# A change to a kernel

A Trainium2 kernel in raw Bass. Each change is traced through the code before it is run; then its result is given, and at the end why.

## The inputs

From the reference program:

~~~python
D_MODEL = 1024
BATCH = 1
SEQ = 1024
DEPTH = 1
CONV_CH = D_MODEL // 2
CONV_WIDTH = 31
N_HEADS = 8
HEAD_DIM = 64
ATTN_WIDTH = N_HEADS * HEAD_DIM
D_FF = ((8 * D_MODEL // 3 + 255) // 256) * 256
Q_BLOCK = 128
EPS = 1e-6
COL_SIZES = (2 * CONV_CH,
             ATTN_WIDTH,
             ATTN_WIDTH,
             ATTN_WIDTH,
             N_HEADS,
             D_MODEL,
             D_MODEL)
IN_COLS = sum(COL_SIZES)
COL_SPLITS = tuple(int(s) for s in np.cumsum(COL_SIZES)[:-1])
CTX_LEN = 256
GRID_W = 64
ATTN_HEADS = 4
ATTN_HEAD_DIM = 64
ATTN_V_DIM = 2 * ATTN_HEAD_DIM
ATTN_QK_W = ATTN_HEADS * 2 * ATTN_HEAD_DIM
ATTN_V_W = ATTN_HEADS * ATTN_V_DIM
CONV_W = 512
CONV_K = 3
MIX_W = ATTN_V_W + CONV_W
PROJ_W = 2 * ATTN_QK_W + ATTN_V_W + 3 * CONV_W
ROPE_BASE = 10000.0
ROT_AXIS = ATTN_HEAD_DIM // 2
N_EXPERTS = 16
CAP_FACTOR = 2
D_EXPERT = 1024
_drawn_inputs = setup_inputs
def setup_inputs(seed=0):
    out = dict(first_inputs(seed))
    for name, value in second_inputs(seed + 1).items():
        if name != "x":
            out[name + "_2"] = value
    return out
def setup_inputs(seed=0):
    import zlib
    import numpy as np
    out = dict(_drawn_inputs(seed))
    spreads = {}
    factors = {'g_conv_ln': 3.253,
     'b_conv_ln': 3.644,
     'g_q': 5.788,
     'g_k': 4.73,
     'norm_post_ffn_2': 4.774,
     'lambda_q1_2': 3.608,
     'lambda_q2_2': 8.0,
     'lambda_k2_2': 8.0,
     'subln_g_2': 5.965}
    for name, (base, spread) in spreads.items():
        noise = np.random.default_rng([zlib.crc32(name.encode()), seed]).standard_normal(out[name].shape)
        drawn = base * np.exp(spread * noise) if base else spread * noise
        out[name] = __import__('jax').numpy.asarray(drawn.astype(out[name].dtype))
    for name, factor in factors.items():
        out[name] = (out[name] * factor).astype(out[name].dtype)
    return out
~~~

## The kernel

This version passes the check below. Parts that the changes do not touch are left out, as marked.

~~~python
from contextlib import ExitStack
import numpy as np
import concourse.bass as bass
from concourse import mybir
ALU = mybir.AluOpType
ACT = mybir.ActivationFunctionType
F32 = mybir.dt.float32
F32R = mybir.dt.float32r
U32 = mybir.dt.uint32
AX = mybir.AxisListType
P = 128
S = 1024
D = 1024
# ... lines 14 to 21 left out
HALVES = (slice(0, 512), slice(512, 1024))
SHARED = (
# ... lines 24 to 28 left out
    (("at_pv", 64), ("ya_mm", 16), ("res_k", 3), ("md_T", 1), ("cx_T", 8), ("kc_mm", 4), ("n3_T", 16),
     ("a2_qk0", 32)),
    (("at_oT", 32), ("ln_sum", 2), ("ln_var", 2), ("yc_mm", 16), ("res_mm", 52), ("vc_mm", 4), ("qk2_mm", 16),
# ... lines 32 to 39 left out
    (("at_exp", 64), ("ga", 16), ("gb", 16), ("ms_hi", 8), ("res_sq", 40), ("n3_hi", 16), ("c2_u", 8),
# ... lines 41 to 50 left out
    (("n1_lo", 16), ("glu", 8), ("fg_two", 1), ("fg_d", 11), ("taps", 124), ("ln_add", 6), ("ln_ms", 2),
# ... lines 52 to 59 left out
    (("ln_mul", 8), ("os_lo", 4), ("cn_lo", 8), ("mg_y", 16), ("n2_hat", 2), ("ffm", 4),
# ... lines 61 to 74 left out
        self.items, self.done, self.slot, self.before, self.landed = [], [], [], [], []
        self.per_raw, self.made_hi, self.made_lo = [0] * len(raw), 0, 0
    def add(self, pieces, done):
        r = len(self.items) % len(self.raw)
        self.per_raw[r] += 16 * len(pieces)
        self.landed.append(self.per_raw[r])
        self.items.append(pieces)
        self.done.append(done)
# ... lines 83 to 92 left out
class Kernel:
# ... lines 94 to 101 left out
    def sem(self, name, count=None):
        chain = self.chain.get(name, ((name, 0),))
        first = chain[0][0]
        if first not in self.sems:
            self.sems[first] = self.ctx.enter_context(self.nc.semaphore(first))
        if count is None:
            return self.sems[first]
        before = [n for n, _ in chain].index(name)
        return self.sems[first], sum(c for _, c in chain[:before]) + count
# ... lines 111 to 131 left out
    def memory(self):
# ... lines 133 to 138 left out
        self.ps = self.ctx.enter_context(nc.psum_tensor("ps", [P, 8, 512], F32))
# ... lines 140 to 180 left out
        self.CNh = [self.r((100, 193, 197, 165)[ct], 1024) for ct in range(4)]
        self.CNl = [self.r(137 + 4 * ct, 1024) for ct in range(4)]
# ... lines 183 to 194 left out
                   "T3": [(piece(k, 0), piece(k, 1)) for k in range(4)],
                   "T4": [(piece(k, 2), piece(k, 3)) for k in range(4)]}
        self.snap1, self.snap16, self.snap165 = f(128, 512), [f(130, 512), f(132, 512)], f(134, 512)
        self.S1 = [f(136, 512), f(138, 512)]
        self.fraw = [[f(32 + 4 * k + 2, 512) for k in range(4)], [f(4 * k + 2, 512) for k in range(4)]]
        self.fraw_first = [f(o, 512) for o in (140, 161, 142, 163)]
        self.araw = [f(153 + 2 * j, 512) for j in range(4)]
        self.asum = [[f(o, 512) for o in (165, 161)], [f(o, 512) for o in (167, 163)]]
        self.arow = [self.misc[32 * r:32 * r + 1, o:o + 512] for r in range(2)]
        self.mrow = [f(137, P), f(137.5, P)]
        self.modT = m(32)
        self.mg, self.mgc = m(8), m(8)
        self.iC = [m(1), m(1)]
        self.xc = [f(96 + 4 * j, D) for j in range(2)]
        self.XC = self.pair(137, 145, 8, CTX)
        self.cx_tmp = [f(104, 256), f(168, 256)]
        self.K2c, self.V2c = f(193, 4, CTX), f(197, 2, 512)
        self.XN = self.pair(0, 32, 8, 1024)
        self.xn_tmp = [f(96 + 2 * j, 512) for j in range(4)]
        self.Q2, self.K2, self.V2 = f(64, 4, 1024), f(105, 4, 1024), f(121, 8, 512)
        self.COS, self.SIN, self.rot = f(137, 1024), f(141, 1024), m(P)
        self.QR, self.QS = [f(96 + 4 * j, 1024) for j in range(2)], [f(80 + 4 * j, 1024) for j in range(2)]
        self.turn_sign = m(1)
        places = (dict(Q=(80, 84), K=(88, 93), L=(98, 153), C=(102, 157)),
                  dict(Q=(137, 141), K=(145, 158), L=(163, 68), C=(167, 151.5)))
        widths = dict(Q=1024, K=1280, L=1024, C=256)
        self.stacks = [{x: [self.r(o, widths[x]) for o in at[x]] for x in at} for at in places]
        self.CV, self.u2 = [f(o, 1024) for o in (137, 141, 145, 105)], f(165, 1024)
        self.MX = self.pair(0, 32, 8, 1024)
        self.PA = [[f(168 + 5 * j, 1280) for j in range(3)], [f(188 - 5 * j, 1280) for j in range(2)]]
        self.PTa, self.PTb = [f(64, 8, P), f(105, 8, P)], [f(103, 2, P), f(104, 2, P)]
        self.OM2, self.SQ2 = [f(150 + 0.5 * j, P) for j in range(2)], f(151, P)
        self.lams, self.lt, self.lamc = f(103, 256), f(104, 128), m(8)
        pairs = lambda n: [[m(1), m(1)] for _ in range(n)]
        self.m8, self.s8, self.r8 = pairs(3), pairs(3), pairs(3)
        self.sub_ss, self.subg = [m(1), m(1)], m(2)
        self.Xt = [f(121 + 4 * i, D) for i in range(8)]
        self.G1, self.MG2, self.SH2, self.G2 = f(96, D), f(117, D), f(100, D), f(117, D)
        self.wr, self.anti = f(104, 8, NE), f(104.5, P)
        self.tmp4, self.junk4 = f(64, D), f(113, D)
        self.scr4 = [f(o, D) for o in (68, 72, 76)]
        self.mst = [m(2), m(2)]
        self.XM = [f(o, 8, P) for o in (105, 109)]
        self.affT, self.affW = f(105, 512), f(107, 512)
        self.mx8 = self.row_parts[0][:, 0:8]
        self.wrm = self.row_parts[1].rearrange("p (a b) -> p a b", a=8)
        self.lg = self.misc[:, o + 2 * P:o + 3 * P].rearrange("p (a b) -> p a b", a=8)
        self.shift_sums, self.shift_logits = self.modT[:, 0:NE], self.modT[:, NE:2 * NE]
        self.ix8, self.top, self.ixf = f(65, P).bitcast(U32), f(65.5, P), f(66, P)
        self.AB, self.mge, self.dif = f(66.5, 64), f(67, NE), f(67.25, NE)
        self.gT, self.iT = m(NE), m(NE).bitcast(U32)
        self.XS, self.YS, self.HID = f(96, D), f(100, D), f(113, D)
        self.XST = [self.pair(64, 68, 8, P), self.pair(105, 109, 8, P)]
        self.HIT = self.pair(72, 76, 8, P)
        self.last_x, self.fjunk = f(64, D), [f(68, D), self.YS]
    def col(self, name, i):
        return self.colsA[:, self.where[name] + i:self.where[name] + i + 1]
    def shift(self, c0, f):
        return self.modT[:, c0 + f:c0 + f + 1]
    def streams(self):
        a, self.strips_done = self.a, 0
        tall = lambda name: a[name][0].rearrange("(c p) n -> p c n", p=P)
        ws = self.ws = Stream("w", [157, 161, 153], 1024)
        w_in = tall("w_in")
        strip = lambda t, c, n=P: [(8, n, t[:, :, c:c + n])]
        for mt in range(4):
            ws.add(strip(w_in, 512 + mt * P), ("glu_mm", 4 * mt + 2))
            ws.add(strip(w_in, mt * P), ("glu_mm", 4 * mt + 4))
        ws.add(strip(w_in, 2560, 8), ("fg_mm", 2))
        self.i_pj = len(ws.items)
        for g in range(4):
            for h in range(2):
                for q in range(3):
                    c = 1024 + q * 512 + g * P
                    ws.add([(4, P, w_in[:, 4 * h:4 * h + 4, c:c + P])], (("pj_half", "pj_mm")[h], 8 * (g + 1)))
        self.i_ga = len(ws.items)
        for mt in range(8):
            ws.add(strip(w_in, 2568 + mt * P), ("ga_mm", 2 * (mt + 1)))
        wco, wao = tall("w_conv_out"), tall("w_attn_out")
        self.i_mg = len(ws.items)
# ... lines 275 to 281 stand in the diff
        self.out_items(wout, 0, 8)
        wfi, wfo = tall("w_ffn_in"), tall("w_ffn_out")
        self.i_gate, self.i_up = [], []
        for f, (gate, up) in enumerate(((138, 140), (134, 136))):
            self.i_gate.append(len(ws.items))
            ws.add(strip(wfi, f * P), ("sm", gate))
            self.i_up.append(len(ws.items))
            ws.add(strip(wfi, FF + f * P), ("sm", up))
        self.i_w2 = len(ws.items)
        by_pair = wfo.rearrange("p (m two) n -> p m two n", two=2)
        sums = self.ffo_dram.rearrange("(m p) (b n) -> p m b n", p=P, b=4)
        for u in range(42):
            name, ms = self.DOWN[u // 6][1], self.down_rows(u)
            src = sums[:, ms, int(name[1]), :] if name[0] == "T" else by_pair[:, ms, int(name[1]), HALVES[int(name[2])]]
            ws.add([(ms.stop - ms.start, 512, src)], self.DOWN_DONE(u))
        w2 = tall("w_in_2")
        self.i_kc = len(ws.items)
        for mt in range(4):
            ws.add(strip(w2, 512 + mt * P), ("kc_mm", mt + 1))
        vhalf = lambda q, k: [(4, 256, w2[:, k:k + 4, 1024 + q * 256:1024 + (q + 1) * 256])]
        for q in range(2):
            for k in (0, 4):
                ws.add(vhalf(q, k), ("vc_mm", 2 * (q + 1)))
        self.i_qk = len(ws.items)
        for n in range(8):
            ws.add(strip(w2, n * P), ("qk2_mm", 2 * (n + 1)))
        for q in range(2):
            for k in (0, 4):
                ws.add(vhalf(q, k), ("v2_mm", 8 * (q + 1)))
        self.i_cv = len(ws.items)
        for ct in range(4):
            for n, o in enumerate((2048, 2560, 1536)):
                ws.add(strip(w2, o + ct * P), ("cv2_mm", 6 * ct + 2 * n + 2))
        self.parts = self.r(169, 3, 2048)
        last = self.r(193, 2048)
        both = [self.parts[:, s, :] for s in (1, 2, 0)] + [last]
        ws.hi, ws.lo = [b[:, 0:1024] for b in both], [b[:, 1024:2048] for b in both]
        for s in range(3):
            for h in range(2):
                ws.hi.append(self.parts[:, s, h * 512:(h + 1) * 512])
                ws.lo.append(self.parts[:, s, 1024 + h * 512:1024 + (h + 1) * 512])
        ws.place(self.weight_slots(), [(2 * s, 2 * s + 1) for s in (1, 2, 0, 3)] + [(c,) for c in range(6)])
        ws.raw = [self.f(o, 1024) for o in ws.raw]
        wo = self.wo = Stream("o", [72, 76, 109, 113, 117], 1024)
        wo2 = tall("w_out_2")
        for k in range(8):
            wo.add([(1, 1024, wo2[:, k:k + 1, :])], None)
        wo.place(range(8), [(c,) for c in range(8)])
        wo.hi = [self.r(o, 2048)[:, 0:1024] for o in (80, 88, 153, 185, 161, 169, 177, 193)]
        wo.lo = [self.r(o, 2048)[:, 1024:2048] for o in (80, 88, 153, 185, 161, 169, 177, 193)]
        wo.raw = [self.f(o, 1024) for o in wo.raw]
        es = self.es = Stream("e", [153, 161, 169, 177, 185, 193, 80, 88], 2048)
        for kind, e in self.PHASES:
            w = a[f"w_{kind}_2"][0, e].rearrange("(c p) n -> p c n", p=P)
            for j in range(4):
                es.add([(2, 1024, w[:, 2 * j:2 * j + 2, :])], ("ex_mm", len(es.items) + 1))
        es.place([i % 4 for i in range(len(es.items))], [(c,) for c in range(4)])
        es.hi = [self.r(o, 4096)[:, 0:2048] for o in (32, 48, 0, 16)]
        es.lo = [self.r(o, 4096)[:, 2048:4096] for o in (32, 48, 0, 16)]
        es.raw = [self.f(o, 2048) for o in es.raw]
        self.F = [es.raw[i // 2][:, i % 2 * D:(i % 2 + 1) * D] for i in range(NT)]
    OUT_BLOCKS = [[(0, 512), (512, 256), (768, 256)]]
    def out_base(self, s):
        return 8 * sum(len(b) for b in self.OUT_BLOCKS[:s])
    def out_items(self, w, f0, nk):
        s = len(self.i_out)
        self.i_out.append([])
        for b, (c0, n) in enumerate(self.OUT_BLOCKS[s]):
            if n == 512:
                cuts = {8: (0, 2, 4, 6, 8), 6: (0, 2, 4, 6), 5: (0, 1, 3, 5)}[nk]
            else:
                cuts = (0, (nk + 1) // 2, nk)
            items = []
            for k0, k1 in zip(cuts, cuts[1:]):
                items.append((len(self.ws.items), k0, k1))
                done = "res_mm", self.out_base(s) + 8 * (b + 1)
                if n == 512 and k1 < nk:
                    self.strips_done += 1
                    done = "res_k", self.strips_done
                self.ws.add([(k1 - k0, n, w[:, f0 + k0:f0 + k1, c0:c0 + n])], done)
# ... lines 362 to 426 left out
    def mm3(self, o, left, right, start, stop):
        self.mm(o, left[0], right[0], start, False)
        self.mm(o, left[0], right[1], False, False)
        return self.mm(o, left[1], right[0], False, stop)
    def sp_front(self):
        sp, a, sem = self.sp, self.a, self.sem
# ... lines 433 to 449 left out
        pool, sem = self.pool, self.sem
# ... lines 451 to 484 left out
        pool, sem = self.pool, self.sem
# ... lines 486 to 508 left out
        act, a, sem = self.act, self.a, self.sem
# ... lines 510 to 517 left out
        act, sem = self.act, self.sem
# ... lines 519 to 546 left out
        dve, sem, ps = self.dve, self.sem, self.ps
# ... lines 548 to 584 left out
        pe, sem, ps, ident = self.pe, self.sem, self.ps, self.ident
# ... lines 586 to 604 left out
        pe, sem = self.pe, self.sem
# ... lines 606 to 613 left out
    def pe_glu(self):
        pe, sem = self.pe, self.sem
        for mt in range(4):
            for part in range(2):
                (w,) = self.operand(self.ws, 2 * mt + part)
                for hf in range(2):
# ... lines 620 to 628 left out
                    for k in range(8):
                        if n < 2:
                            pe.wait_ge(*sem("n1_lo", 8 * n + k + 1))
                        t = self.mm3(self.ps[:, n % 8, :], (w[0][:, k], w[1][:, k]),
# ... lines 633 to 639 left out
        pe, sem, ps, ident = self.pe, self.sem, self.ps, self.ident
# ... lines 641 to 645 left out
        for mt in range(4):
# ... lines 647 to 654 left out
        for mt in range(4):
# ... lines 656 to 669 left out
        pe, sem, ps = self.pe, self.sem, self.ps
        self.operand(self.ws, 8)
        both = self.ws.hi[self.ws.slot[8]][:, 0:P].rearrange("p (k n) -> p k n", k=8)
        for hf in range(2):
# ... lines 674 to 679 left out
        pe, sem, ps = self.pe, self.sem, self.ps
# ... lines 681 to 687 left out
        act, sem = self.act, self.sem
# ... lines 689 to 691 left out
        for hf in range(2):
# ... lines 693 to 700 left out
        dve, sem = self.dve, self.sem
# ... lines 702 to 721 left out
    def dve_taps(self, n):
        dve, sem = self.dve, self.sem
        for k in range(self.taps, min(self.taps + n, 124)):
            tap, ct = k // 4, k % 4
            wc = self.colsB[:, (30 - tap) * 4 + ct:(30 - tap) * 4 + ct + 1]
            if tap == 0:
                dve.wait_ge(*sem("glu", 8))
                dve.wait_ge(*sem("cols", 3))
                for j in range(2):
                    dve.wait_ge(*sem(f"t_out{j}", 64))
                dve.tensor_scalar(self.CO[:, ct, :], self.CA[:, ct, :], wc, self.col("b_dw", ct), ALU.mult,
                                  ALU.add).then_inc(sem("taps"), 1)
            else:
                dve.wait_ge(*sem("taps", k - 3))
                dve.scalar_tensor_tensor(out=self.CO[:, ct, tap:], in0=self.CA[:, ct, 0:S - tap], scalar=wc,
                                         in1=self.CO[:, ct, tap:], op0=ALU.mult, op1=ALU.add).then_inc(
                    sem("taps"), 1)
        self.taps = min(self.taps + n, 124)
# ... lines 740 to 745 left out
        pe, sem, ps = self.pe, self.sem, self.ps
# ... lines 747 to 751 left out
        dve, sem = self.dve, self.sem
# ... lines 753 to 761 left out
    UNITS = [(i, h) for i in range(NT) for h in range(2)]
    def wide_before(self, g, u):
        return 8 * g + max(0, u - 8)
    def tile_bank(self, t):
        return (5, 7)[t % 2]
    def scores_of(self, u):
        b0, kw = 2 * (u % 2), (self.UNITS[u][0] + 1) * P
        return b0, self.ps[:, b0:b0 + 1 + (kw > 512), :].rearrange("p a b -> p (a b)")[:, 0:kw]
    def unit(self, s, back):
        n = s - 4 - back
        return (n // 16, n % 16) if 0 <= n < 64 else (None, None)
    def tile(self, s, back):
        n = s - back
        return (n // 16, n % 16 // 2) if n % 2 == 0 and 0 <= n < 64 else (None, None)
    def pe_attention(self):
        for s in range(71):
            g, t = self.tile(s, 3)
            if g is not None:
                self.pe_turn_qk(g, t)
            g, u = self.unit(s, 3)
            if g is not None and u % 2:
                self.pe_turn_o(g, u)
            self.pe_dense(s, 0)
            g, u = self.unit(s, 0)
            if g is not None:
                self.pe_scores(g, u)
            if s == 0:
                self.pe_turn_forget()
            g, u = self.unit(s, 2)
            if g is not None:
                self.pe_values(g, u)
            g, u = self.unit(s, 1)
            if g is not None:
                self.pe_turn_p(g, u, 0)
            self.pe_dense(s, 1)
            if s >= 67:
                self.pe_gate_tile(3, s - 67)
            if s == 1:
                self.pe_cumulate()
            if g is not None and u >= 8:
                self.pe_turn_p(g, u, 1)
    def pe_dense(self, s, part):
        quarter = 2 * (s % 2) + part
        if s < 64:
            self.pe_project(s // 16, s % 16 // 2, quarter)
        elif s < 70:
            self.pe_gate_tile((s - 64) // 2, quarter)
    def act_attention(self):
        for s in range(71):
            if s == 64:
                self.high(self.ws, self.i_ga + 2)
            elif s and s % 16 == 15:
                if s == 63:
                    self.act.wait_ge(*self.sem("t_out2", 48))
                self.high(self.ws, min(self.i_pj + 6 * (s // 16 + 1) + 3, self.i_ga + 1))
            g, t = self.tile(s, 2)
            if g is not None:
                self.act_squares(g, t)
                self.act_values(g, t)
            g, t = self.tile(s, 3)
            if g is not None:
                self.act_turn_qk(g, t)
            g, u = self.unit(s, 3)
            if g is not None and u % 2:
                self.act_copy_o(g, u)
            if 0 < s < 64 and s % 16 == 0:
                self.high(self.ws, self.i_pj + 6 * (s // 16 + 1))
            g, u = self.unit(s, 1)
            if g is not None:
                self.act_copy_p(g, u)
            g, u = self.unit(s, 2)
            if g is not None:
                self.act_scale(g, u)
            g, u = self.unit(s, 0)
            if g is not None:
                self.act_exp(g, u)
            g, u = self.unit(s, 1)
            if g is not None and u >= 8:
                self.act_copy_p_rest(g, u)
            if s in (67, 69):
# ... lines 842 to 848 stand in the diff
                self.dve_cumulate()
            if s == 64:
                self.low(self.ws, self.i_ga + 2)
            elif s and s % 16 == 15:
                self.low(self.ws, min(self.i_pj + 6 * (s // 16 + 1) + 3, self.i_ga + 1))
            tg, t = self.tile(s, 2)
            if tg is not None:
                self.dve_mean_squares(tg, t)
            lg, lt = self.tile(s, 3)
            if lg is not None and (lt or not lg):
                self.dve_low_qk(lg, lt)
            g, u = self.unit(s, 0)
            if g is not None:
                self.dve_largest(g, u)
            if 0 < s < 64 and s % 16 == 0:
                self.low(self.ws, self.i_pj + 6 * (s // 16 + 1))
            if lg and lt == 0:
                self.dve_low_qk(lg, lt)
            g, u = self.unit(s, 1)
            if g is not None:
                self.dve_inverse_sum(g, u)
            if tg is not None:
                self.dve_normed(tg, t)
            taps = self.TAPS[s % 16] if 4 <= s < 64 else 3 * (s > 64)
            if taps == 3:
                self.dve_taps(1)
            self.dve_taps(min(taps, 2))
    def pe_project(self, g, t, quarter):
        pe, sem, ps = self.pe, self.sem, self.ps
        if quarter in (0, 2):
            for q in range(3):
                self.operand(self.ws, self.i_pj + 6 * g + 3 * (quarter // 2) + q)
        if quarter == 0 and 8 * g + t >= 2:
            pe.wait_ge(*sem("qk_ev", 8 * g + t - 1))
            pe.wait_ge(*sem("qk_lo", 8 * g + t - 1))
        elif quarter == 0:
            pe.wait_ge(*sem(("glu_sig", "glu")[t], 8))
        w = lambda k: (self.parts[:, :, k * P:(k + 1) * P], self.parts[:, :, 1024 + k * P:1024 + (k + 1) * P])
        for k in (2 * quarter, 2 * quarter + 1):
            m = self.mm3(ps[:, self.tile_bank(t), 0:384],
                         (self.HT[0][:, k, t * P:(t + 1) * P], self.HT[1][:, k, t * P:(t + 1) * P]), w(k), k == 0, k == 7)
        if quarter % 2:
            m.then_inc(sem(("pj_half", "pj_mm")[quarter // 2]), 1)
    def segments(self, g, t):
        return [self.ps[:, self.tile_bank(t), s * P:(s + 1) * P] for s in range(3)]
    def act_squares(self, g, t):
        act, sem = self.act, self.sem
        n = 8 * g + t
        act.wait_ge(*sem("pj_mm", n + 1))
        if n:
            act.wait_ge(*sem("pj_st", n))
        act.activation(self.SQ, self.ps[:, self.tile_bank(t), 0:2 * P], ACT.Square).then_inc(sem("pj_sq"), 1)
    def act_values(self, g, t):
        n = 8 * g + t
        if n >= 10:
            self.act.wait_ge(*self.sem("at_pv", 16 * ((n - 10) // 8 + 1)))
        self.act.copy(self.VV[n % 10], self.segments(g, t)[2]).then_inc(self.sem("pj_v"), 1)
    def dve_mean_squares(self, g, t):
        dve, sem = self.dve, self.sem
        n, j = 8 * g + t, t % 2
        dve.wait_ge(*sem("pj_sq", n + 1))
        if n >= 2:
            dve.wait_ge(*sem("pj_inv", n - 1))
        dve.tensor_reduce(self.st4[j], self.SQ.rearrange("p (h d) -> p h d", h=4), AX.X, ALU.add).then_inc(
            sem("pj_st"), 1)
        dve.wait_ge(*sem("pj_st", n + 1))
        dve.tensor_scalar(self.st4[j], self.st4[j], 1.0 / 64, EPS, ALU.mult, ALU.add).then_inc(sem("pj_ms"), 1)
    def dve_normed(self, g, t):
        dve, sem = self.dve, self.sem
        n, j = 8 * g + t, t % 2
        dve.wait_ge(*sem("pj_inv", n + 1))
        dve.wait_ge(*sem("pj_v", n + 1))
        if n >= 2:
            dve.wait_ge(*sem("qk_T", n - 1))
        dve.tensor_tensor(
            self.QK[j][:, :, 0:64], self.ps[:, self.tile_bank(t), 0:2 * P].rearrange("p (h d) -> p h d", h=4),
            self.iv4[j].rearrange("p (h o) -> p h o", o=1).to_broadcast([P, 4, 64]), ALU.mult).then_inc(
            sem("pj_nrm"), 1)
    def pool_project(self):
        pool, sem = self.pool, self.sem
# ... lines 929 to 945 left out
        pe, sem, ps = self.pe, self.sem, self.ps
# ... lines 947 to 955 left out
        act, sem, n = self.act, self.sem, 8 * g + t
# ... lines 957 to 969 left out
        pool, sem, n = self.pool, self.sem, 8 * g + t
# ... lines 971 to 976 left out
        dve, sem, n = self.dve, self.sem, 8 * g + t
# ... lines 978 to 985 left out
        pe, sem = self.pe, self.sem
# ... lines 987 to 1007 left out
        dve, sem = self.dve, self.sem
# ... lines 1009 to 1014 left out
        act, sem = self.act, self.sem
# ... lines 1016 to 1024 left out
        pe, sem, ps = self.pe, self.sem, self.ps
# ... lines 1026 to 1040 left out
        act, sem = self.act, self.sem
# ... lines 1042 to 1044 left out
            act.wait_ge(*sem("at_pv", 16 * g + u - 1))
        act.copy(self.PT[j][:, 0:w, :].rearrange("p a b -> p (a b)"), self.ps[:, 4, 0:w * P]).then_inc(sem("at_pta"), 1)
    def act_copy_p_rest(self, g, u):
        act, sem, j = self.act, self.sem, u % 2
# ... lines 1049 to 1053 left out
        dve, sem, j = self.dve, self.sem, u % 2
# ... lines 1055 to 1059 left out
        pe, sem = self.pe, self.sem
# ... lines 1061 to 1072 left out
        m.then_inc(sem("at_pv"), 1)
    def act_scale(self, g, u):
        act, sem = self.act, self.sem
        (i, h), pair = self.UNITS[u], 8 * g + self.UNITS[u][0]
        act.wait_ge(*sem("at_pv", 16 * g + u + 1))
# ... lines 1078 to 1083 left out
        pe, sem = self.pe, self.sem
# ... lines 1085 to 1090 left out
        act, sem, i = self.act, self.sem, self.UNITS[u][0]
# ... lines 1092 to 1098 left out
    def pe_gate_tile(self, n, quarter):
        pe, sem = self.pe, self.sem
        mt, hf = n // 2, n % 2
        (w,) = self.operand(self.ws, self.i_ga + mt)
        if n < 2:
            pe.wait_ge(*sem("qk_ev", 31 + n))
            pe.wait_ge(*sem("qk_lo", 31 + n))
        elif n < 4:
            pe.wait_ge(*sem("at_exp", 63))
        elif n < 6:
            pe.wait_ge(*sem("ga", n - 1))
        elif n < 8:
            pe.wait_ge(*sem("at_exp", 64))
        else:
            pe.wait_ge(*sem("ga", n - 3))
        for k in (2 * quarter, 2 * quarter + 1):
            m = self.mm3(self.ps[:, self.gate_bank(n), :], (w[0][:, k], w[1][:, k]),
                         (self.HT[0][:, k, HALVES[hf]], self.HT[1][:, k, HALVES[hf]]), k == 0, k == 7)
        if quarter == 3:
            m.then_inc(sem("ga_mm"), 1)
    def act_gate_tile(self, n):
        mt, hf = n // 2, n % 2
        self.act.wait_ge(*self.sem("ga_mm", n + 1))
        self.act.wait_ge(*self.sem("at_qk", 64))
        self.act.activation(self.GA[:, mt, HALVES[hf]], self.ps[:, self.gate_bank(n), :], ACT.Sigmoid).then_inc(
            self.sem("ga"), 1)
    def pe_gate_a(self):
        pe, sem, ps = self.pe, self.sem, self.ps
        for mt in range(8):
            for n in (2 * mt, 2 * mt + 1):
                if n >= 4:
                    for quarter in range(4):
                        self.pe_gate_tile(n, quarter)
            if mt == 4:
                pe.wait_ge(*sem("ln_add", 3))
                pe.wait_ge(*sem("ga", 3))
                pe.wait_ge(*sem("at_pta", 64))
                pe.wait_ge(*sem("at_ptb", 32))
                for hf in range(2):
                    self.mm(ps[:, 4 + hf, :], self.ones, self.CA[:, 0, HALVES[hf]], True, True).then_inc(sem("ln_sum"), 1)
            if mt == 5:
                pe.wait_ge(*sem("ln_add", 6))
                for hf in range(2):
                    self.mm(ps[:, 4 + hf, :], self.ones, self.CA[:, 0, HALVES[hf]], True, True).then_inc(sem("ln_var"), 1)
    def act_gate_a(self):
        act, sem, ps = self.act, self.sem, self.ps
        act.wait_ge(*sem("at_pv", 64))
        for mt in range(8):
            self.high(self.ws, self.i_ga + mt + 3)
            for n in (2 * mt, 2 * mt + 1):
                if n >= 4:
                    self.act_gate_tile(n)
            if mt == 4:
                for n in range(8):
                    hf, ct = n // 4, n % 4
                    act.wait_ge(*sem("ln_mid", n + 1))
                    act.activation(self.CA[:, ct, HALVES[hf]], self.CO[:, ct, HALVES[hf]], ACT.Square).then_inc(
                        sem("ln_sq"), 1)
            if mt == 5:
                for hf in range(2):
                    r = self.rs[:, HALVES[hf]]
                    act.wait_ge(*sem("ln_ms", hf + 1))
                    act.activation(r, r, ACT.Sqrt).then_inc(sem("ln_root"), 1)
            if mt == 6:
                self.act_normed()
    def act_normed(self):
        act, sem = self.act, self.sem
        act.wait_ge(*sem("at_ot", 32))
        act.wait_ge(*sem("ln_var", 2))
        for c in range(4):
            act.activation(self.OTh[:, c, :], self.OT[:, c, :], ACT.Copy).then_inc(sem("os_hi"), 1)
        for n in range(8):
            hf, ct = n // 4, n % 4
            v = self.CO[:, ct, HALVES[hf]]
            act.wait_ge(*sem("ln_mul", n + 1))
            act.activation(v, v, ACT.Silu, bias=self.col("b_conv_ln", ct), scale=self.col("g_conv_ln", ct)).then_inc(
                sem("cn"), 1)
            act.wait_ge(*sem("cn", n + 1))
            act.activation(self.CNh[ct][:, HALVES[hf]], v, ACT.Copy).then_inc(sem("cn_hi"), 1)
    def dve_gate_a(self):
# ... lines 1179 to 1185 stand in the diff
                    dve.tensor_tensor(self.CA[:, c, :], self.CO[:, 2 * c, :], self.CO[:, 2 * c + 1, :], ALU.add).then_inc(
                        sem("ln_add"), 1)
                dve.wait_ge(*sem("ln_add", 2))
                dve.tensor_tensor(self.CA[:, 0, :], self.CA[:, 0, :], self.CA[:, 1, :], ALU.add).then_inc(sem("ln_add"), 1)
                for n in range(8):
                    hf, ct = n // 4, n % 4
                    v = self.CO[:, ct, HALVES[hf]]
                    dve.wait_ge(*sem("ln_sum", hf + 1))
                    dve.scalar_tensor_tensor(out=v, in0=ps[:, 4 + hf, :], scalar=-1.0 / 512, in1=v, op0=ALU.mult,
                                             op1=ALU.add).then_inc(sem("ln_mid"), 1)
            if mt == 4:
                dve.wait_ge(*sem("ln_sq", 8))
                for c in (0, 2):
                    dve.tensor_tensor(self.CA[:, c, :], self.CA[:, c, :], self.CA[:, c + 1, :], ALU.add).then_inc(
                        sem("ln_add"), 1)
                dve.wait_ge(*sem("ln_add", 5))
                dve.tensor_tensor(self.CA[:, 0, :], self.CA[:, 0, :], self.CA[:, 2, :], ALU.add).then_inc(sem("ln_add"), 1)
            if mt == 5:
                for hf in range(2):
                    r = self.rs[:, HALVES[hf]]
                    dve.wait_ge(*sem("ln_var", hf + 1))
                    if hf == 0:
                        dve.wait_ge(*sem("at_pv", 64))
                    dve.tensor_scalar(r, ps[:, 4 + hf, :], 1.0 / 512, EPS, ALU.mult, ALU.add).then_inc(sem("ln_ms"), 1)
                    dve.wait_ge(*sem("ln_root", hf + 1))
                    dve.reciprocal(r, r).then_inc(sem("ln_rec"), 1)
                    dve.wait_ge(*sem("ln_rec", hf + 1))
                    for ct in range(4):
                        v = self.CO[:, ct, HALVES[hf]]
                        dve.tensor_tensor(v, v, r, ALU.mult).then_inc(sem("ln_mul"), 1)
            if mt == 6:
                for c in range(4):
                    dve.wait_ge(*sem("os_hi", c + 1))
                    dve.tensor_tensor(self.OTl[:, c, :], self.OT[:, c, :], self.OTh[:, c, :].bitcast(F32),
                                      ALU.subtract).then_inc(sem("os_lo"), 1)
                for n in range(8):
                    hf, ct = n // 4, n % 4
                    dve.wait_ge(*sem("cn_hi", n + 1))
                    dve.tensor_tensor(self.CNl[ct][:, HALVES[hf]], self.CO[:, ct, HALVES[hf]],
                                      self.CNh[ct][:, HALVES[hf]].bitcast(F32), ALU.subtract).then_inc(sem("cn_lo"), 1)
    def pe_merge(self):
        pe, sem, ps = self.pe, self.sem, self.ps
        for mt in range(8):
            (w,) = self.operand(self.ws, self.i_mg + 2 * mt)
            for hf in range(2):
                n = 2 * mt + hf
                pe.wait_ge(*sem("ga", min(13 + n, 16)))
                if n >= 4:
                    pe.wait_ge(*sem("gb", n - 3))
                for k in range(8):
                    t = self.mm3(ps[:, n % 4, :], (w[0][:, k], w[1][:, k]),
                                 (self.HT[0][:, k, HALVES[hf]], self.HT[1][:, k, HALVES[hf]]), k == 0, k == 7)
                t.then_inc(sem("gb_mm"), 1)
# ... lines 1239 to 1253 stand in the diff
                else:
                    pe.wait_ge(*sem("at_scaled", 64))
                    pe.wait_ge(*sem("at_ot", 32))
                for k in range(4):
# ... lines 1258 to 1263 stand in the diff
            self.high(self.ws, self.i_mg + 2 * mt + 3)
            for hf in range(2):
                n = 2 * mt + hf
                act.wait_ge(*sem("gb_mm", n + 1))
                if mt:
                    act.wait_ge(*sem("mg_add", n - 1))
                else:
                    act.wait_ge(*sem("ln_mul", 8))
                act.activation(self.sg[hf], self.ps[:, n % 4, :], ACT.Sigmoid).then_inc(sem("gb"), 1)
            self.high(self.ws, self.i_mg + 2 * mt + 4)
    def dve_merge(self):
        dve, sem, ps = self.dve, self.sem, self.ps
        dve.wait_ge(*sem("ga", 16))
        for mt in range(8):
            self.low(self.ws, self.i_mg + 2 * mt + 4)
# ... lines 1279 to 1291 stand in the diff
                if (mt, hf) == (7, 0):
                    self.dve_merged_low((2,))
    def pool_residual(self):
        self.pool.wait_ge(*self.sem("ya_mm", 16))
        for i in range(NT):
            self.pool.dma_start(self.X[:, i, :], self.x_in[i * P:(i + 1) * P, :]).then_inc(self.sem(f"xr{i}"), 16)
    def act_wout(self):
        self.act.wait_ge(*self.sem("gb_mm", 16))
        for k in range(8):
            self.act.wait_ge(*self.sem("mg_add", 2 * k + 2))
            self.act.activation(self.MS[0][:, k], self.GA[:, k, :], ACT.Copy).then_inc(self.sem("ms_hi"), 1)
        for b in range(3):
            self.act_out_block(0, b)
    def used_one_by_one(self, s, b):
        items = [item for item, _, _ in self.i_out[s][b]]
        return items if self.OUT_BLOCKS[s][b][1] == 512 else items[:1]
    def act_out_block(self, s, b):
        for item in self.used_one_by_one(s, b):
            self.high(self.ws, self.ahead(item))
        for i in range(NT):
            self.act_square(0, b, i, *self.OUT_BLOCKS[s][b])
            if b == 2:
                self.act_norm2(i)
    def act_square(self, last, b, i, c0, cols):
        n = 24 * last + 8 * b + i
        self.act.wait_ge(*self.sem("res", n + 1))
        if n >= 2:
            self.act.wait_ge(*self.sem("res_sq", n - 1 + last))
        self.act.activation(self.jk[last][i % 2][:, 0:cols], self.X[:, i, c0:c0 + cols], ACT.Square,
                            accum_out=self.ss3[:, i, b:b + 1]).then_inc(self.sem("res_sq"), 1)
    def dve_merged_low(self, ks):
        for k in ks:
            self.dve.wait_ge(*self.sem("ms_hi", k + 1))
            self.dve.tensor_tensor(self.MS[1][:, k], self.GA[:, k, :], self.MS[0][:, k].bitcast(F32),
                                   ALU.subtract).then_inc(self.sem("ms_lo"), 1)
    def dve_wout(self):
        self.dve_merged_low(range(4, 8))
        for b in range(3):
            self.dve_out_block(0, b)
    def dve_out_block(self, s, b):
        for item in self.used_one_by_one(s, b):
            self.low(self.ws, self.ahead(item))
        for i in range(NT):
            if s == 0 and b == 0:
                self.dve.wait_ge(*self.sem(f"xr{i}", 16))
            self.dve_residual(s, b, i)
            if (s, b) == (0, 2):
                self.dve_norm2(i)
    def out_bank(self, s, b, i):
        return i if self.OUT_BLOCKS[s][b][1] == 512 else 5 + (8 * (b - 1) + i) % 3
    def dve_residual(self, s, b, i):
        (c0, n), bank = self.OUT_BLOCKS[s][b], self.out_bank(s, b, i)
        x = self.X[:, i, c0:c0 + n]
        self.dve.wait_ge(*self.sem("res_mm", self.out_base(s) + 8 * b + i + 1))
        self.dve.tensor_tensor(x, self.ps[:, bank, 0:n], x, ALU.add).then_inc(self.sem("res"), 1)
    def pe_wout(self):
        left = lambda k, i: (self.MS[0][:, k, i * P:(i + 1) * P], self.MS[1][:, k, i * P:(i + 1) * P])
        for b in range(3):
            self.pe_out_block(0, b, left)
    def pe_out_block(self, s, b, left):
        if self.OUT_BLOCKS[s][b][1] == 512:
            self.pe_out_wide(s, b, left)
        else:
            self.pe_out_narrow(s, b, left)
    def pe_out_wide(self, s, b, left):
        pe, sem, base = self.pe, self.sem, self.out_base(s)
        nk = self.i_out[s][b][-1][2]
        for item, k0, k1 in self.i_out[s][b]:
            (w,) = self.operand(self.ws, item)
            for i in range(NT):
                if b:
                    if k0 == 0:
                        pe.wait_ge(*sem("res", base + 8 * (b - 1) + i + 1))
                elif i == 0:
                    for k in range(k0, k1):
                        pe.wait_ge(*sem("ms_lo", k + 1))
                if s == 0 and b == 0 and k0 == 0:
                    if i == 0:
                        pe.wait_ge(*sem("gb", 16))
                    elif i == 4:
                        pe.wait_ge(*sem("mg_y", 16))
                    elif i == 6:
                        pe.wait_ge(*sem("mg_z", 16))
                for k in range(k0, k1):
                    t = self.mm3(self.ps[:, i, :], left(k, i), (w[0][:, k - k0], w[1][:, k - k0]), k == 0, k == nk - 1)
# ... lines 1377 to 1380 left out
    def pe_out_narrow(self, s, b, left):
        pe, sem, base = self.pe, self.sem, self.out_base(s)
        items = self.i_out[s][b]
        ws = [self.operand(self.ws, item)[0] for item, _, _ in items]
        nk = items[-1][2]
        for i in range(NT):
            n = 8 * (b - 1) + i
            pe.wait_ge(*sem("res", base + 6 + n if n < 3 else base + 8 + n - 2))
            for (_, k0, k1), w in zip(items, ws):
                for k in range(k0, k1):
                    t = self.mm3(self.ps[:, self.out_bank(s, b, i), 0:256], left(k, i),
# ... lines 1392 to 1414 left out
        pe, sem = self.pe, self.sem
# ... lines 1416 to 1433 left out
        pe, sem = self.pe, self.sem
# ... lines 1435 to 1444 left out
        act, sem = self.act, self.sem
# ... lines 1446 to 1540 left out
        before = q - (2 if half else 4)
# ... lines 1542 to 1551 left out
        sp, sem = self.sp, self.sem
# ... lines 1553 to 1560 left out
        dve, sem = self.dve, self.sem
# ... lines 1562 to 1579 left out
        pe, sem = self.pe, self.sem
# ... lines 1581 to 1589 left out
        dve, sem = self.dve, self.sem
# ... lines 1591 to 1601 left out
        pool, sem = self.pool, self.sem
# ... lines 1603 to 1608 left out
        pool, sem = self.pool, self.sem
# ... lines 1610 to 1613 left out
        act, sem = self.act, self.sem
# ... lines 1615 to 1624 left out
        dve, sem = self.dve, self.sem
# ... lines 1626 to 1640 left out
        act, sem = self.act, self.sem
# ... lines 1642 to 1647 left out
        dve, sem = self.dve, self.sem
# ... lines 1649 to 1653 left out
        sp, sem = self.sp, self.sem
# ... lines 1655 to 1666 left out
        pool, sem = self.pool, self.sem
# ... lines 1668 to 1675 left out
        dve, sem = self.dve, self.sem
# ... lines 1677 to 1683 left out
        act, sem = self.act, self.sem
# ... lines 1685 to 1696 left out
        dve, sem = self.dve, self.sem
# ... lines 1698 to 1704 left out
    def pe_ffn_plain(self):
        pe, sem, ps = self.pe, self.sem, self.ps
        for f in range(2):
            (w,) = self.operand(self.ws, self.i_gate[f])
            for hf in range(2):
# ... lines 1710 to 1713 left out
                for k in range(8):
                    if (f, hf) == (0, 1):
                        pe.wait_ge(*sem("n2_lo", 9 + k))
                    t = self.mm3(ps[:, 4 * f + hf, :], (w[0][:, k], w[1][:, k]),
# ... lines 1718 to 1722 left out
            for hf in range(2):
                for k in range(8):
                    t = self.mm3(ps[:, 4 * f + 2 + hf, :], (w[0][:, k], w[1][:, k]),
# ... lines 1726 to 1732 left out
        dve, sem = self.dve, self.sem
        for hf in range(2):
# ... lines 1735 to 1739 left out
    def pe_product(self, t):
        pe, sem = self.pe, self.sem
# ... lines 1742 to 1770 left out
        for k in range(4):
            if q == 0 and right[0] == "T":
                pe.wait_ge(*sem("tl", self.right_made(right, k)))
            done = self.mm3(self.ps[:, bank, :], (hi[:, k], lo[:, k]), self.right_part(right, k),
# ... lines 1775 to 1777 left out
        act, sem = self.act, self.sem
# ... lines 1779 to 1804 left out
        dve, sem = self.dve, self.sem
# ... lines 1806 to 1832 left out
        dve, sem = self.dve, self.sem
# ... lines 1834 to 1855 left out
        places.update(S2=places["A11"], S3=places["A22"], S4=places["A12"])
# ... lines 1857 to 1865 left out
        pool, sem = self.pool, self.sem
# ... lines 1867 to 1944 left out
        pool, sem = self.pool, self.sem
# ... lines 1946 to 1999 left out
        sp, sem = self.sp, self.sem
# ... lines 2001 to 2023 left out
        act, sem = self.act, self.sem
# ... lines 2025 to 2036 left out
        dve, sem = self.dve, self.sem
# ... lines 2038 to 2041 left out
        pe, sem = self.pe, self.sem
# ... lines 2043 to 2049 left out
    def pe_down(self):
        pe, sem = self.pe, self.sem
        def block(u, k, i, w):
            s, c = u // 6, slice(512 * k + i * P, 512 * k + (i + 1) * P)
            first, last = u % 6 == 0 and k == 0, u % 6 == 5
            return self.mm3(self.ps[:, self.down_bank(s, i), :], (self.H2[0][:, u % 8, c], self.H2[1][:, u % 8, c]),
# ... lines 2056 to 2074 left out
        ws = [self.operand(self.ws, self.i_w2 + u)[0] for u in range(39, 42)]
# ... lines 2076 to 2137 left out
    def pool_load_mod(self):
        pool, sem = self.pool, self.sem
# ... lines 2140 to 2155 left out
        for j, c in enumerate((2, 5, 4, 3)):
            ps, cs = slice(64 + 8 * j, 72 + 8 * j), slice(c * D, (c + 1) * D)
            pool.dma_start(row[ps, :], by_col(self.mod_dram[0:1, cs])).then_inc(sem("dma_rows"), 16)
            pool.dma_start(bias[ps, :], by_col(self.a["b_ada_2"][:, cs])).then_inc(sem("dma_rows"), 16)
# ... lines 2160 to 2164 left out
        dve, sem = self.dve, self.sem
# ... lines 2166 to 2176 left out
        dve, sem, modT = self.dve, self.sem, self.modT
# ... lines 2178 to 2201 left out
        pe, sem = self.pe, self.sem
# ... lines 2203 to 2215 left out
        dve, sem = self.dve, self.sem
# ... lines 2217 to 2228 left out
    def pe_context_keys(self):
        pe, sem, ps = self.pe, self.sem, self.ps
        XC = self.XC
        for mt in range(4):
            (w,) = self.operand(self.ws, self.i_kc + mt)
            for k in range(8):
# ... lines 2235 to 2238 left out
                t = self.mm3(ps[:, mt, 0:CTX], (w[0][:, k], w[1][:, k]), (XC[0][:, k], XC[1][:, k]), k == 0, k == 7)
            t.then_inc(sem("kc_mm"), 1)
    def pe_context_values(self, q, step):
        pe, sem, XC = self.pe, self.sem, self.XC
# ... lines 2243 to 2245 left out
        for i, kh in ((step, 0), (step, 1)) if q == 0 else ((0, step), (1, step)):
            (w,) = self.operand(self.ws, i0 + kh)
            for k in range(4 * kh, 4 * kh + 4):
                t = self.mm3(self.ps[:, 4 + 2 * q + i, 0:256],
# ... lines 2250 to 2254 left out
        act, sem, ps = self.act, self.sem, self.ps
        for mt in range(4):
# ... lines 2257 to 2267 left out
        pe, sem = self.pe, self.sem
# ... lines 2269 to 2283 left out
        act, sem = self.act, self.sem
# ... lines 2285 to 2308 left out
        dve, sem = self.dve, self.sem
# ... lines 2310 to 2337 left out
        pool, sem = self.pool, self.sem
# ... lines 2339 to 2348 left out
        pool, sem = self.pool, self.sem
# ... lines 2350 to 2358 left out
        dve, sem = self.dve, self.sem
        dve.wait_ge(*sem("places", 48))
        dve.tensor_reduce(self.turn_sign, self.rot, AX.X, ALU.add, negate=True).then_inc(sem("rp_sign"), 1)
# ... lines 2362 to 2364 left out
        dve, sem = self.dve, self.sem
# ... lines 2366 to 2376 left out
    def pe_qkv2(self):
        pe, sem, ps = self.pe, self.sem, self.ps
        XN = self.XN
        for n in range(16):
# ... lines 2381 to 2389 left out
            for k in range(8):
                t = self.mm3(ps[:, n % 4, :], (w[0][:, k], w[1][:, k]),
                             (XN[0][:, k, HALVES[hf]], XN[1][:, k, HALVES[hf]]), k == 0, k == 7)
            t.then_inc(sem("qk2_mm"), 1)
        for q in range(2):
# ... lines 2395 to 2398 left out
            for i, kh in steps:
# ... lines 2400 to 2405 left out
                for k in range(4 * kh, 4 * kh + 4):
                    t = self.mm3(ps[:, n % 4, 0:256], (XN[0][:, k, i * P:(i + 1) * P], XN[1][:, k, i * P:(i + 1) * P]),
# ... lines 2408 to 2411 left out
        act, sem, ps = self.act, self.sem, self.ps
# ... lines 2413 to 2444 left out
        dve, sem = self.dve, self.sem
# ... lines 2446 to 2506 left out
    def pe_conv2(self):
        pe, sem, ps = self.pe, self.sem, self.ps
        for ct in range(4):
            for n in range(3):
                (w,) = self.operand(self.ws, self.i_cv + 3 * ct + n)
                for hf in range(2):
# ... lines 2513 to 2521 left out
                    for k in range(8):
                        t = self.mm3(ps[:, bank, :], (w[0][:, k], w[1][:, k]),
# ... lines 2524 to 2534 left out
        act, sem = self.act, self.sem
# ... lines 2536 to 2549 left out
        dve, sem, ps, u = self.dve, self.sem, self.ps, self.u2
# ... lines 2551 to 2584 left out
        pool, a, sem = self.pool, self.a, self.sem
# ... lines 2586 to 2601 left out
        dve, sem, lam, c, t = self.dve, self.sem, self.lams, self.lamc, self.lt
# ... lines 2603 to 2634 left out
    def pe_scores2(self, u, mp):
        pe, sem = self.pe, self.sem
# ... lines 2637 to 2645 left out
        for c in range(3):
            cs = slice(c * 512, min(c * 512 + 512, 1280))
            o = self.ps[:, 3 * mp + c, 0:cs.stop - cs.start]
            self.mm(o, q, sk["K"][mp][:, cs], True, False)
            t = self.mm(o, q, sk["L"][mp][:, cs] if c < 2 else sk["C"][mp], False, True)
        t.then_inc(sem(f"a2_qk{mp}"), 1)
    def pe_attention2(self):
        pe, sem, ps = self.pe, self.sem, self.ps
# ... lines 2654 to 2702 left out
        act, sem, ps = self.act, self.sem, self.ps
# ... lines 2704 to 2778 left out
        dve, sem = self.dve, self.sem
# ... lines 2780 to 2785 left out
        dve, sem, ps = self.dve, self.sem, self.ps
# ... lines 2787 to 2832 left out
        pool, sem = self.pool, self.sem
# ... lines 2834 to 2849 left out
        sp, sem = self.sp, self.sem
# ... lines 2851 to 2861 left out
        pool, sem = self.pool, self.sem
# ... lines 2863 to 2894 left out
    def pe_out_products(self, i, ks, qs=(0, 1)):
        for k in ks:
            self.pe.wait_ge(*self.sem("o_lo", k + 1))
            hi, lo = self.wo.hi[k], self.wo.lo[k]
            for q in qs:
                t = self.mm3(self.ps[:, 2 * (i % 2) + q, :],
# ... lines 2901 to 2904 left out
        pe, sem = self.pe, self.sem
# ... lines 2906 to 2913 left out
        pe, sem = self.pe, self.sem
# ... lines 2915 to 2940 left out
        act, sem = self.act, self.sem
# ... lines 2942 to 2963 left out
        dve, sem = self.dve, self.sem
# ... lines 2965 to 3001 left out
        dve, sem, x = self.dve, self.sem, self.scr4[i % 3]
# ... lines 3003 to 3016 left out
        pe, sem = self.pe, self.sem
# ... lines 3018 to 3025 left out
        dve, sem = self.dve, self.sem
# ... lines 3027 to 3323 left out
    def pe_strip(self, kind, e, j, qs=(0, 1)):
# ... lines 3325 to 3328 left out
        for c in range(2):
            k = 2 * j + c
            for q in qs:
                t = self.mm3(self.ps[:, b0 + q, :], (x[0][:, k], x[1][:, k]), (hi[:, c, HALVES[q]], lo[:, c, HALVES[q]]),
# ... lines 3333 to 3617 left out
~~~

## The check

Each version is built for the chip and then run in the instruction-level simulator with its race detector on. The run must end, and the outputs must be finite and agree with the reference within bounds. A version can fail by a data race, a semaphore race, a deadlock, NaN or inf, wrong values, a read of memory that it has not written, or a refusal by the build. The simulator fills memory that was never written with NaN and refuses most reads of bytes that still belong to an earlier tile.

## Change 1, to the kernel above

~~~diff
--- before.py
+++ after.py
@@ -275,7 +275,7 @@
         for mt in range(8):
             cs = slice(mt * P, (mt + 1) * P)
             ws.add(strip(w_in, 3592 + mt * P), ("gb_mm", 2 * (mt + 1)))
-            ws.add([(4, P, wco[:, :, cs]), (4, P, wao[:, :, cs])], ("ya_mm", 2 * (mt + 1)))
+            ws.add([(4, P, wco[:, :, cs]), (4, P, wao[:, :, cs])], ("yc_mm", 2 * (mt + 1)))
         wout = tall("w_out")
         self.i_wo = len(ws.items)
         self.i_out = []
@@ -842,7 +842,7 @@
                 self.act_gate_tile((s - 67) // 2)
         self.act_gate_tile(2)
         self.act_gate_tile(3)
-    TAPS = (2, 2, 2, 2, 1, 1, 1, 1, 1, 1, 1, 1, 2, 2, 1, 1)
+    TAPS = (3, 3, 2, 3, 1, 1, 1, 1, 1, 1, 1, 1, 2, 3, 1, 1)
     def dve_attention(self):
         for s in range(71):
             if s == 2:
@@ -1179,7 +1179,7 @@
         dve, sem, ps = self.dve, self.sem, self.ps
         for mt in range(8):
             self.low(self.ws, self.i_ga + mt + 3)
-            self.dve_taps(8 if mt < 2 else 124)
+            self.dve_taps(6 if mt < 1 else 124)
             if mt == 3:
                 dve.wait_ge(*sem("taps", 124))
                 for c in range(2):
@@ -1239,15 +1239,6 @@
             wc, wa = self.operand(self.ws, self.i_mg + 2 * mt + 1)
             for hf in range(2):
                 n = 2 * mt + hf
-                pe.wait_ge(*sem("cn_lo", 4 * hf + 4))
-                if mt:
-                    pe.wait_ge(*sem("mg_y", n - 1))
-                else:
-                    pe.wait_ge(*sem("ln_ms", 2))
-                for k in range(4):
-                    t = self.mm3(ps[:, 4 + hf, :], (wc[0][:, k], wc[1][:, k]),
-                                 (self.CNh[k][:, HALVES[hf]], self.CNl[k][:, HALVES[hf]]), k == 0, k == 3)
-                t.then_inc(sem("yc_mm"), 1)
                 pe.wait_ge(*sem("os_lo", 4))
                 if mt:
                     pe.wait_ge(*sem("mg_z", n - 1))
@@ -1258,6 +1249,15 @@
                     t = self.mm3(ps[:, 6 + hf, :], (wa[0][:, k], wa[1][:, k]),
                                  (self.OTh[:, k, HALVES[hf]], self.OTl[:, k, HALVES[hf]]), k == 0, k == 3)
                 t.then_inc(sem("ya_mm"), 1)
+                pe.wait_ge(*sem("cn_lo", 4 * hf + 4))
+                if mt:
+                    pe.wait_ge(*sem("mg_y", n - 1))
+                else:
+                    pe.wait_ge(*sem("ln_ms", 2))
+                for k in range(4):
+                    t = self.mm3(ps[:, 4 + hf, :], (wc[0][:, k], wc[1][:, k]),
+                                 (self.CNh[k][:, HALVES[hf]], self.CNl[k][:, HALVES[hf]]), k == 0, k == 3)
+                t.then_inc(sem("yc_mm"), 1)
     def act_merge(self):
         act, sem = self.act, self.sem
         for mt in range(8):
@@ -1279,13 +1279,13 @@
             for hf in range(2):
                 n = 2 * mt + hf
                 ga = self.GA[:, mt, HALVES[hf]]
-                dve.wait_ge(*sem("yc_mm", n + 1))
-                dve.tensor_tensor(ga, ps[:, 4 + hf, :], ga, ALU.mult).then_inc(sem("mg_y"), 1)
-                if mt == 7:
-                    self.dve_merged_low(((0, 1), (3,))[hf])
                 dve.wait_ge(*sem("gb", n + 1))
                 dve.wait_ge(*sem("ya_mm", n + 1))
                 dve.tensor_tensor(self.sg[hf], ps[:, 6 + hf, :], self.sg[hf], ALU.mult).then_inc(sem("mg_z"), 1)
+                if mt == 7:
+                    self.dve_merged_low(((0, 1), (3,))[hf])
+                dve.wait_ge(*sem("yc_mm", n + 1))
+                dve.tensor_tensor(ga, ps[:, 4 + hf, :], ga, ALU.mult).then_inc(sem("mg_y"), 1)
                 dve.wait_ge(*sem("mg_y", n + 1))
                 dve.wait_ge(*sem("mg_z", n + 1))
                 dve.tensor_tensor(ga, ga, self.sg[hf], ALU.add).then_inc(sem("mg_add"), 1)
~~~

### Trace

1. The diff in order.
- `streams`: the `wco`/`wao` item's release moves from `ya_mm` to `yc_mm`, same count.
- `TAPS`: four of sixteen entries grow.
- `dve_gate_a`: 6 taps at trip 0, the remainder at trip 1.
- `pe_merge`: the `ya` block (bank 6+hf, OTh/OTl) now precedes the `yc` block (bank 4+hf, CNh/CNl).
- `dve_merge`: `mg_z` and the low parts precede `mg_y`.

2. Do the taps still total 124? Steps 4 to 15 give 1*8+2+3+1+1 = 15. Each later round of 16 gives 3+3+2+3+8+2+3+1+1 = 26, and three give 78, so 93. Step 64 gives 0, and steps 65 to 70 give 18, so 111. Gate trip 0 gives 117; trip 1 asks for 124 and `min(..., 124)` stops it there. `taps` 124 is waited at trip 3.

3. Can three taps in one step break the chain over one channel? Tap k waits `taps` k-3, so update k-4 of the same `ct` has completed. Three taps use three channels, and tap k+2 waits k-1. Step 4 still issues one tap, so its `glu`, `cols` and `t_out` waits are where they were.

4. Is the weight slot held long enough? For mt=0, `ya_mm` now reaches 2 before the second `yc` group reads `wc`. The release `("yc_mm", 2*(mt+1))` is 2, the last increment of that trip; at mt=7 it is 16. The Trainium skill's TensorE page says matmuls complete in program order, so `yc_mm` 2 covers both `ya` groups.

5. Do shared semaphores keep their order? `yc_mm` follows `at_oT` 32, `ln_sum` 2, `ln_var` 2, giving offset 36, then `res_mm`. `ya_mm` follows `at_pv` 64. All are PE increments and the segments stay sequential. On DVE, `ln_mul`, `os_lo`, `cn_lo`, `mg_y` also stay sequential.

6. Banks. The first `ya` (n=0, bank 6) formerly came behind `cn_lo` 4 and `ln_ms` 2. It still waits `os_lo` 4, `at_scaled` 64 and `at_ot` 32; `os_lo` comes after DVE's whole attention. Gate tiles 0 and 1 are covered by `ga` 13 in the preceding gb block. The first `yc` keeps `cn_lo` 4 and `ln_ms` 2 before bank 4. For n=6, `mg_z` 5 and `mg_y` 5 cover n=4's reads. For n=15 both wait 14, n=13's reads. `pe_out_wide` waits `mg_y` 16 and `mg_z` 16 before banks 4 and 6, so the skill's rule against two engines in one PSUM bank holds.

7. Deadlock at the end? DVE at (7,0) waits `ms_hi` 2. ACT reaches it after `gb` 15 and 16, which wait `mg_add` 13 and 14, both from n<=13. A left-out `high` may wait `yc_mm` 16, but PE's n=15 needs only `mg_y` 14 and `mg_z` 14. `ms_hi` 1 and 2 need `mg_add` 2 and 4. At hf=1, `ms_hi` 4 needs `mg_add` 8. No cycle appears.

8. DVE data: `mg_z` waits `gb` and `ya_mm`; `mg_y` waits `yc_mm`; the add waits both n+1 counts. `sg[hf]` is rewritten by ACT only after `mg_add` n-1, the add two trips back. Both products read one PSUM tensor and one SBUF tensor, as before.

9. Who else used `ya_mm` as meaning that both products are finished? `self.pool.wait_ge(*self.sem("ya_mm", 16))` precedes the loads into `X`. Formerly it implied `yc_mm` 16; now the last `yc` group may still read CNh and CNl (CNl at 137 to 153). Does `X` cover them? The lines placing `X` and OTh/OTl are left out. A 32 KiB `X` could be the space of OTh and OTl alone, which `ya_mm` 16 still releases, or could reach CNl, which it would not. Nothing printed shows an overlap with CN, so this remains open.

10. Weighing: taps, weight release, banks and waits on every engine close. The riskiest access is the residual load behind `ya_mm` 16; that line closes it for OT operands and leaves CN operands to an unseen placement. An overlap would make a data race, met before any wrong value. The forecast is a pass, with that race as the alternative.

Verdict before the run: it passes the check (chance of passing: 62 in 100).

### Result

The version passed the check. It also gave the right result on a Trainium2 chip.

## Why change 1 passed

A near version failed with a data race:

~~~text
RaceCondition: Single-core race (core 0)
WRITE(r173056_6144_242) without proper synchronization with prior op READ(r173056_6144_242) which is PE instruction #2747, but this WRITE is only synchronized with PE instructions through #2745.
Prior Instruction I-4442 :  PE Matmult out=[dt.float32@ps_set+2560:[[4096, 128], [1, 512]]] in=[dt.float32r@r140288_1024_92_set+512:[[1024, 128], [1, 512]], dt.float32r@r173056_6144_242_set:[[6144, 128], [1, 128]]] start_tensor_calc=False stop_tensor_calc=False tile_size=(128, 128) tile_position=(0, 0) 
[cut]
~~~

From that version to this one:

~~~diff
--- before.py
+++ after.py
@@ -276,5 +276,5 @@
             cs = slice(mt * P, (mt + 1) * P)
             ws.add(strip(w_in, 3592 + mt * P), ("gb_mm", 2 * (mt + 1)))
-            ws.add([(4, P, wco[:, :, cs]), (4, P, wao[:, :, cs])], ("ya_mm", 2 * (mt + 1)))
+            ws.add([(4, P, wco[:, :, cs]), (4, P, wao[:, :, cs])], ("yc_mm", 2 * (mt + 1)))
         wout = tall("w_out")
         self.i_wo = len(ws.items)
~~~

The easiest place to break is the release of the weight slot that holds `wc` and `wa` together. After the swap in `pe_merge`, the `ya` products are issued first and the `yc` products last, so the last reader of the slot is the `yc` group. Released on `ya_mm`, the slot could be refilled while the `yc` products still read `wc`. The line that keeps it right is `ws.add([(4, P, wco[:, :, cs]), (4, P, wao[:, :, cs])], ("yc_mm", 2 * (mt + 1)))`.

The near version kept `("ya_mm", 2 * (mt + 1))` there. Its message names a WRITE to `r173056_6144_242` against PE instruction #2747, a Matmult that reads that tensor as an operand and writes `ps_set+2560`; 2560 is 5*512, bank 5, hence `ps[:, 4 + hf, :]` with hf = 1, a `yc` product. The write was ordered only through #2745. The writer's instruction is cut off; likely it is the rounding of a later strip into the same part of `self.parts`.

The Trainium skill's TensorE page says matmuls complete in program order, so `yc_mm` at 2*(mt+1) also covers both `ya` groups of that trip. In the kernel before the change, `ya` was last, which made `ya_mm` the right release there.

The trace in hindsight. The forecast was right. Step 4 decided it: the last reader of the slot is the second `yc` group, and the release follows it. Its numbers hold, 2 at mt=0 and 16 at mt=7. The tap total recounts: 15 + 78 + 18 = 111, then 6 and 7 make 124. The `yc_mm` offset 32 + 2 + 2 = 36 holds.

Step 9 rested on the left-out placement of `X`, and step 7 allowed for a left-out `high`. The run settles both for the simulator: no race on CNh or CNl behind `ya_mm` 16, and no deadlock. Step 9's fear of an early release through `ya_mm` was the right kind of doubt; the near version shows it at the weight slot.

To carry over. When two groups of matmuls that read one weight slot swap order, check that the slot's release counts the semaphore of the group now issued last, and look for every other wait that used the old last semaphore to mean both were done.
